# Placement of the late state-space build and state steps in the GpSimd engine's weight-split schedule

A Trainium2 kernel in raw Bass, reviewed for correctness before it was run.

## The reference

~~~python
import math
import jax, jax.numpy as jnp
from jax import lax
import numpy as np
D_MODEL = 1024
BATCH = 1
SEQ = 512
DEPTH = 2
N_A = DEPTH // 2
N_B = DEPTH - N_A
PLE_DIM = 256
SSM_WIDTH = D_MODEL
SSM_GROUP = 16
SSM_GROUPS = SSM_WIDTH // SSM_GROUP
SSM_STATE = 64
SSM_CHUNK = 128
DT_MIN = 0.001
DT_MAX = 0.1
HEAD_DIM = 64
V_DIM = 2 * HEAD_DIM
N_HEADS = D_MODEL // V_DIM
ATTN_WIDTH = N_HEADS * V_DIM
Q_BLOCK = 128
REL_BUCKETS = 32
REL_MAX_EXACT = REL_BUCKETS // 2
REL_MAX_DIST = 128
EPS = 1e-6
NEG_INF = -1e30
kernel_name = "yoco_s5_diffattn_hybrid"
def rmsnorm(x, g=None):
    xf = x.astype(jnp.float32)
    y = xf * lax.rsqrt(jnp.mean(xf * xf, axis=-1, keepdims=True) + EPS)
    if g is not None:
        y = y * g.astype(jnp.float32)
    return y.astype(x.dtype)
def cmul(ar, ai, br, bi):
    return ar * br - ai * bi, ar * bi + ai * br
def s5_scan(u, lam_re, lam_im, log_dt, b_re, b_im, c_re, c_im, d):
    f32 = jnp.float32
    bsz, seq, _ = u.shape
    uf = u.astype(f32).reshape(bsz, seq, SSM_GROUPS, SSM_GROUP)
    dt = jnp.exp(log_dt.astype(f32))[:, None]
    lr, li = lam_re.astype(f32), lam_im.astype(f32)
    mag = jnp.exp(lr * dt)
    ab_re, ab_im = mag * jnp.cos(li * dt), mag * jnp.sin(li * dt)
    den = lr * lr + li * li
    nr, ni = ab_re - 1.0, ab_im
    f_re = (nr * lr + ni * li) / den
    f_im = (ni * lr - nr * li) / den
    bb_re, bb_im = cmul(f_re[..., None], f_im[..., None], b_re.astype(f32), b_im.astype(f32))
    cr, ci = c_re.astype(f32), c_im.astype(f32)
    n_chunks = seq // SSM_CHUNK
    u_chunks = uf.reshape(bsz, n_chunks, SSM_CHUNK, SSM_GROUPS, SSM_GROUP).transpose(1, 0, 2, 3, 4)
    a_shape = (bsz, SSM_CHUNK, SSM_GROUPS, SSM_STATE)
    a_re = jnp.broadcast_to(ab_re, a_shape)
    a_im = jnp.broadcast_to(ab_im, a_shape)
    def combine(e1, e2):
        a1r, a1i, b1r, b1i = e1
        a2r, a2i, b2r, b2i = e2
        ar, ai = cmul(a2r, a2i, a1r, a1i)
        br, bi = cmul(a2r, a2i, b1r, b1i)
        return ar, ai, br + b2r, bi + b2i
    def chunk_step(carry, uc):
        h_re, h_im = carry
        bu_re = jnp.einsum('btgc,gpc->btgp', uc, bb_re)
        bu_im = jnp.einsum('btgc,gpc->btgp', uc, bb_im)
        pr, pi, sr, si = lax.associative_scan(combine, (a_re, a_im, bu_re, bu_im), axis=1)
        hr, hi = cmul(pr, pi, h_re[:, None], h_im[:, None])
        sr, si = sr + hr, si + hi
        y = jnp.einsum('btgp,gcp->btgc', sr, cr) - jnp.einsum('btgp,gcp->btgc', si, ci)
        return (sr[:, -1], si[:, -1]), y
    init = (jnp.zeros((bsz, SSM_GROUPS, SSM_STATE), f32), jnp.zeros((bsz, SSM_GROUPS, SSM_STATE), f32))
    _, ys = lax.scan(chunk_step, init, u_chunks)
    y = ys.transpose(1, 0, 2, 3, 4).reshape(bsz, seq, SSM_WIDTH)
    y = y + d.astype(f32) * uf.reshape(bsz, seq, SSM_WIDTH)
    return y.astype(u.dtype)
def ssm_layer(x, norm_g, w_in, lam_re, lam_im, log_dt, b_re, b_im, c_re, c_im, d, w_glu, w_out):
    h = rmsnorm(x, norm_g)
    u, z = jnp.split(h @ w_in, 2, axis=-1)
    y = jax.nn.gelu(s5_scan(u, lam_re, lam_im, log_dt, b_re, b_im, c_re, c_im, d))
    ga, gb = jnp.split(y @ w_glu, 2, axis=-1)
    y = ga * jax.nn.sigmoid(gb)
    return (y * jax.nn.silu(z)) @ w_out
def shared_kv(x, kv_norm_g, w_k, w_v, k_norm_g):
    bsz, seq, _ = x.shape
    h = rmsnorm(x, kv_norm_g)
    k = rmsnorm((h @ w_k).reshape(bsz, seq, N_HEADS, 2, HEAD_DIM), k_norm_g)
    v = (h @ w_v).reshape(bsz, seq, N_HEADS, V_DIM)
    return k, v
def rel_bucket(rel):
    n = jnp.maximum(rel, 0)
    nf = jnp.maximum(n, 1).astype(jnp.float32)
    large = REL_MAX_EXACT + (jnp.log(nf / REL_MAX_EXACT) / math.log(REL_MAX_DIST / REL_MAX_EXACT)
                             * (REL_BUCKETS - REL_MAX_EXACT)).astype(jnp.int32)
    large = jnp.minimum(large, REL_BUCKETS - 1)
    return jnp.where(n < REL_MAX_EXACT, n, large)
def diff_attn_layer(x, k, v, rel_bias, layer_idx, norm_g, w_in, q_norm_g,
                    lam_q1, lam_k1, lam_q2, lam_k2, subln_g, w_out):
    f32 = jnp.float32
    bsz, seq, _ = x.shape
    h = rmsnorm(x, norm_g)
    q, z = jnp.split(h @ w_in, 2, axis=-1)
    q = rmsnorm(q.reshape(bsz, seq, N_HEADS, 2, HEAD_DIM), q_norm_g)
    lam_init = 0.8 - 0.6 * math.exp(-0.3 * layer_idx)
    lam = (jnp.exp(jnp.sum(lam_q1.astype(f32) * lam_k1.astype(f32)))
           - jnp.exp(jnp.sum(lam_q2.astype(f32) * lam_k2.astype(f32))) + lam_init)
    n_blocks = seq // Q_BLOCK
    qb = q.reshape(bsz, n_blocks, Q_BLOCK, N_HEADS, 2, HEAD_DIM).transpose(1, 0, 2, 3, 4, 5)
    k_pos = jnp.arange(seq, dtype=jnp.int32)
    scale = HEAD_DIM ** -0.5
    table = rel_bias.astype(f32)
    def block(args):
        q_blk, blk = args
        q_pos = blk * Q_BLOCK + jnp.arange(Q_BLOCK, dtype=jnp.int32)
        rel = q_pos[:, None] - k_pos[None, :]
        bias = table[rel_bucket(rel)].transpose(2, 0, 1)
        s = jnp.einsum('bqhcd,bkhcd->bchqk', q_blk, k, preferred_element_type=f32) * scale + bias
        s = jnp.where(rel >= 0, s, NEG_INF)
        pm = jax.nn.softmax(s, axis=-1)
        attn = pm[:, 0] - lam * pm[:, 1]
        return jnp.einsum('bhqk,bkhe->bqhe', attn.astype(v.dtype), v)
    o = lax.map(block, (qb, jnp.arange(n_blocks, dtype=jnp.int32)))
    o = o.transpose(1, 0, 2, 3, 4).reshape(bsz, seq, N_HEADS, V_DIM)
    o = (rmsnorm(o, subln_g) * (1.0 - lam_init)).reshape(bsz, seq, ATTN_WIDTH)
    return (o * jax.nn.silu(z)) @ w_out
def per_layer_embed(x, p_i, w_proj, w_gate):
    return x + jax.nn.sigmoid(rmsnorm(x) @ w_gate) * (p_i @ w_proj)
def setup_inputs(seed: int = 0) -> dict:
    key = jax.random.key(seed)
    ks = iter(jax.random.split(key, 40))
    def nrm(shape, std):
        return jax.random.normal(next(ks), shape, jnp.float32) * std
    def gain(shape):
        return 1.0 + nrm(shape, 0.02)
    E, G, P, C = SSM_WIDTH, SSM_GROUPS, SSM_STATE, SSM_GROUP
    inp = {}
    inp['x'] = nrm((BATCH, SEQ, D_MODEL), 1.0)
    inp['p'] = nrm((DEPTH, BATCH, SEQ, PLE_DIM), 1.0)
    inp['a_norm_g'] = gain((N_A, D_MODEL))
    inp['a_w_in'] = nrm((N_A, D_MODEL, 2 * E), D_MODEL ** -0.5)
    inp['a_lam_re'] = -0.5 + nrm((N_A, G, P), 0.01)
    inp['a_lam_im'] = jnp.float32(math.pi) * jnp.arange(P, dtype=jnp.float32) + nrm((N_A, G, P), 0.01)
    inp['a_log_dt'] = jax.random.uniform(next(ks), (N_A, G), jnp.float32, math.log(DT_MIN), math.log(DT_MAX))
    inp['a_b_re'] = nrm((N_A, G, P, C), (2 * C) ** -0.5)
    inp['a_b_im'] = nrm((N_A, G, P, C), (2 * C) ** -0.5)
    inp['a_c_re'] = nrm((N_A, G, C, P), 0.5)
    inp['a_c_im'] = nrm((N_A, G, C, P), 0.5)
    inp['a_d'] = nrm((N_A, E), 1.0)
    inp['a_w_glu'] = nrm((N_A, E, 2 * E), E ** -0.5)
    inp['a_w_out'] = nrm((N_A, E, D_MODEL), E ** -0.5)
    inp['kv_norm_g'] = gain((D_MODEL,))
    inp['w_k'] = nrm((D_MODEL, N_HEADS * 2 * HEAD_DIM), D_MODEL ** -0.5)
    inp['w_v'] = nrm((D_MODEL, N_HEADS * V_DIM), D_MODEL ** -0.5)
    inp['k_norm_g'] = gain((HEAD_DIM,))
    inp['b_norm_g'] = gain((N_B, D_MODEL))
    inp['b_w_in'] = nrm((N_B, D_MODEL, N_HEADS * 2 * HEAD_DIM + ATTN_WIDTH), D_MODEL ** -0.5)
    inp['b_q_norm_g'] = gain((N_B, HEAD_DIM))
    inp['b_lam_q1'] = nrm((N_B, HEAD_DIM), 0.1)
    inp['b_lam_k1'] = nrm((N_B, HEAD_DIM), 0.1)
    inp['b_lam_q2'] = nrm((N_B, HEAD_DIM), 0.1)
    inp['b_lam_k2'] = nrm((N_B, HEAD_DIM), 0.1)
    inp['b_subln_g'] = gain((N_B, V_DIM))
    inp['b_w_out'] = nrm((N_B, ATTN_WIDTH, D_MODEL), ATTN_WIDTH ** -0.5)
    inp['rel_bias'] = nrm((REL_BUCKETS, N_HEADS), 0.5)
    inp['ple_w_proj'] = nrm((DEPTH, PLE_DIM, D_MODEL), 0.5 * PLE_DIM ** -0.5)
    inp['ple_w_gate'] = nrm((DEPTH, D_MODEL, D_MODEL), D_MODEL ** -0.5)
    return inp
def reference(x, p, a_norm_g, a_w_in, a_lam_re, a_lam_im, a_log_dt, a_b_re, a_b_im,
              a_c_re, a_c_im, a_d, a_w_glu, a_w_out, kv_norm_g, w_k, w_v, k_norm_g,
              b_norm_g, b_w_in, b_q_norm_g, b_lam_q1, b_lam_k1, b_lam_q2, b_lam_k2,
              b_subln_g, b_w_out, rel_bias, ple_w_proj, ple_w_gate):
    k = v = None
    for i in range(DEPTH):
        if i < N_A:
            j = i
            x = x + ssm_layer(x, a_norm_g[j], a_w_in[j], a_lam_re[j], a_lam_im[j], a_log_dt[j],
                              a_b_re[j], a_b_im[j], a_c_re[j], a_c_im[j], a_d[j], a_w_glu[j], a_w_out[j])
        else:
            if i == N_A:
                k, v = shared_kv(x, kv_norm_g, w_k, w_v, k_norm_g)
            j = i - N_A
            x = x + diff_attn_layer(x, k, v, rel_bias, i, b_norm_g[j], b_w_in[j], b_q_norm_g[j],
                                    b_lam_q1[j], b_lam_k1[j], b_lam_q2[j], b_lam_k2[j],
                                    b_subln_g[j], b_w_out[j])
        x = per_layer_embed(x, p[i], ple_w_proj[i], ple_w_gate[i])
    return x
_drawn_inputs = setup_inputs
def setup_inputs(seed=0):
    import zlib
    import numpy as np
    out = dict(_drawn_inputs(seed))
    spreads = {}
    factors = {'a_norm_g': 7.872,
     'a_lam_re': 8.0,
     'kv_norm_g': 5.733,
     'k_norm_g': 8.0,
     'b_norm_g': 5.893,
     'b_q_norm_g': 8.0,
     'b_lam_q1': 5.462,
     'b_lam_k1': 8.0,
     'b_subln_g': 8.0}
    for name, (base, spread) in spreads.items():
        noise = np.random.default_rng([zlib.crc32(name.encode()), seed]).standard_normal(out[name].shape)
        drawn = base * np.exp(spread * noise) if base else spread * noise
        out[name] = __import__('jax').numpy.asarray(drawn.astype(out[name].dtype))
    for name, factor in factors.items():
        out[name] = (out[name] * factor).astype(out[name].dtype)
    return out
~~~

## The kernel before

This version passed the check below.

Parts that the change does not touch are left out, as marked.

~~~python
import math
from contextlib import ExitStack
import numpy as np
import concourse.bass as bass
from concourse import mybir
F32 = mybir.dt.float32
F32R = mybir.dt.float32r
ACT = mybir.ActivationFunctionType
ALU = mybir.AluOpType
AX = mybir.AxisListType
P = 128
D = 1024
T = 512
KT = D // P
CH = 8
NC = T // CH
G = 64
GC = 16
ST = 64
GT = P // GC
PADJ = 2 * CH - 1
H = 8
HD = 64
QB = T // P
PLE = 256
PK = PLE // P
EPS = 1e-6
LAM_INIT = 0.8 - 0.6 * math.exp(-0.3 * 1)
NEG = -1e30
BUCKETS = 32
REV = 640
RAW, RING = 2, 4
C_ID, C_J1, C_J2, C_ONE, C_BLK, C_HOT = 0, P, 2 * P, 3 * P, 4 * P, 5 * P
C_SGN = C_HOT + REV
C_END = C_SGN + 1
V_AG, V_D, V_KVG, V_BG, V_QG, V_KG, V_SUB, V_ROWS = 0, 8, 16, 24, 32, 33, 34, 35
TWO_PI = 2 * math.pi
PI_A = 6.28125
PI_B = float(np.float32(np.round((TWO_PI - PI_A) * 2 ** 20) / 2 ** 20))
PI_C = float(np.float32(TWO_PI - PI_A - PI_B))
MAGIC = 12582912.0
S_IN, S_GLU, S_P0, S_OUT, S_G0, S_H, S_P1, S_BO, S_G1, S_END = (
    0, 16, 32, 34, 42, 50, 82, 84, 92, 100)
N_PAR = 4 + 4 + 3 + 1 + 1
T_MOVES = ((0, 128, 0), (32, 32, 0), (64, 32, 32), (96, 32, 64), (64, 64, 0), (96, 32, 0))
T_COPIES = len(T_MOVES)
# ... lines 47 to 54 left out
IN_ORDER = in_order()
SLAB_OF = {x: i for i, x in enumerate(IN_ORDER)}
# ... lines 57 to 64 left out
HEAD_ORDER = head_order()
# ... lines 66 to 70 left out
LEAD = 4
def build(nc, a, out):
    xd = nc.dram_tensor("xT_spill", (KT, P, T), F32, kind="Internal").ap()
    zd = nc.dram_tensor("gate_spill", (KT, P, T), F32, kind="Internal").ap()
    x1d = nc.dram_tensor("x1_spill", (KT, P, T), F32, kind="Internal").ap()
    ud = nc.dram_tensor("u_turn", (KT, P, T), F32, kind="Internal").ap()
    yd = nc.dram_tensor("y_turn", (KT, P, T), F32, kind="Internal").ap()
    bd = nc.dram_tensor("bias_rows", (H, P, REV), F32, kind="Internal").ap()
    def mk(name, shape, dt=F32):
        return nc.sbuf_tensor(name, shape, dt)
    with ExitStack() as keep:
        def sb(name, shape, dt=F32):
            return keep.enter_context(mk(name, shape, dt))
        def sem(name):
            return keep.enter_context(nc.semaphore(name))
# ... lines 86 to 91 left out
        VT = sb("VT", [P, V_ROWS])
        R = sb("R", [P, T])
# ... lines 94 to 100 left out
        with ExitStack() as s5:
            def sa(name, shape, dt=F32):
                return s5.enter_context(mk(name, shape, dt))
            Y = sa("Y", [P, KT, T])
            Pp = sa("Pp", [P, GT, PADJ, GC])
            Win = sa("Win", [P, GT, P])
            TT = sa("TT", [P, 2, GT, CH, GC])
            M = sa("M", [P, 2, GT, CH, GC])
# ... lines 109 to 119 left out
            U = sa("U", [P, 4, GT, NC])
# ... lines 121 to 174 left out
        bk = [keep.enter_context(nc.psum_tensor(f"bank{i}", [P, T], F32)) for i in range(8)]
# ... lines 176 to 228 left out
        def cmul(tt, link, A, B, t, dst, n, i, j):
# ... lines 230 to 232 left out
            A, B = A[:, 0:n, :], B[:, 0:n, :]
# ... lines 234 to 252 left out
        LR_, LI_, DT_, XR_, TH_, KQ_, RR_, SN_, SH_, CO_, MG_, T1_, T2_, FR_, FI_, DN_ = range(16)
        lam_v = view(yT, 448, [[64, 4], [1, 64]])
        block = keep.enter_context(nc.Block())
        @block.sync
        def _(sp):
            sent = [0]
            def slab_source(S):
                def w(t, c, n=P):
                    return t[:, c:c + n].rearrange("(k p) c -> p k c", p=P)
                if S < S_GLU:
                    kind, m = IN_ORDER[S]
                    return w(a["a_w_in"][0], m * P + (D if kind == "z" else 0))
                if S < S_P0:
                    m, half = divmod(S - S_GLU, 2)
                    return w(a["a_w_glu"][0], m * P + (0 if half else D))
                if S_H <= S < S_P1:
                    kind, m = HEAD_ORDER[S - S_H]
                    t = {"k": a["w_k"], "v": a["w_v"]}.get(kind, a["b_w_in"][0])
                    return w(t, m * P + (D if kind == "z" else 0))
                for base, end, t, c0, n in (
                        (S_P0, S_OUT, a["ple_w_proj"][0], 0, T), (S_OUT, S_G0, a["a_w_out"][0], 0, P),
                        (S_G0, S_H, a["ple_w_gate"][0], 0, P), (S_P1, S_BO, a["ple_w_proj"][1], 0, T),
                        (S_BO, S_G1, a["b_w_out"][0], 0, P), (S_G1, S_END, a["ple_w_gate"][1], 0, P)):
                    if base <= S < end:
                        return w(t, c0 + (S - base) * n, n)
            def slabs(upto):
                while sent[0] <= min(upto, S_END - 1):
                    S = sent[0]
                    after(sp, s.w_split, S - RAW + 1)
                    src = slab_source(S)
                    dst = raw[S % RAW][:].rearrange("p (k c) -> p k c", c=src.shape[2])
                    sp.dma_start(dst, src).then_inc(raw_in[S % RAW], 16)
                    sent[0] += 1
            def dma(dst, src, which=s.par_in):
                sp.dma_start(dst, src).then_inc(which, 16)
            sp.dma_start(cst[:], a["consts"]).then_inc(s.cst_in, 16)
            dma(view(yT, 2 * P, [[1, P]], p0=V_AG, np_=KT), a["a_norm_g"][0].rearrange("(k p) -> k p", p=P), s.ag_in)
            xv = a["x"][0].rearrange("(n s) d -> s n d", s=CH)
            for j in range(QB):
                for i in range(2):
                    sp.dma_start(xrow[i * NC:(i + 1) * NC, j * D:(j + 1) * D], xv[2 * j + i]).then_inc(s.x_in, 16)
            slabs(1)
            for i in range(2):
                for n, t in ((0, a["a_lam_re"][0]), (P, a["a_lam_im"][0])):
                    dma(view(yT, n + i * ST, [[1, ST]], np_=G), t)
                dma(view(yT, 2 * P + i * HD, [[1, HD]], p0=V_QG, np_=1), a["b_q_norm_g"])
                dma(view(yT, 2 * P + i * HD, [[1, HD]], p0=V_KG, np_=1), a["k_norm_g"].rearrange("(a n) -> a n", a=1))
            for r, t in ((V_D, a["a_d"][0]), (V_KVG, a["kv_norm_g"]), (V_BG, a["b_norm_g"][0])):
                dma(view(yT, 2 * P, [[1, P]], p0=r, np_=KT), t.rearrange("(k p) -> k p", p=P))
            dma(view(yT, 2 * P, [[1, P]], p0=V_SUB, np_=1), a["b_subln_g"])
            dma(view(yT, 384, [[1, G]]), bass.AP(a["a_log_dt"].tensor, 0, [[0, P], [1, G]]))
            for i, t in enumerate((a["a_c_re"][0], a["a_c_im"][0])):
                dma(view(M, i * ST, [[P, KT], [1, ST]]), t.rearrange("(k g) c p -> (g c) k p", k=KT), s.c_in)
            for i, t in enumerate((a["a_b_re"][0], a["a_b_im"][0])):
                dma(XB1[i * ST:(i + 1) * ST], t.rearrange("g p c -> p g c"), s.b_in)
            for i, n in enumerate(("b_lam_q1", "b_lam_k1", "b_lam_q2", "b_lam_k2")):
                dma(view(yT, 448 + i * 64, [[1, HD]]), bass.AP(a[n].tensor, 0, [[0, P], [1, HD]]), s.lamv_in)
            dma(small[0:BUCKETS, 8:16], a["rel_bias"], s.hot_in)
            for k in range(KT):
                sp.wait_ge(s.x_copied, k + 1)
                sp.dma_start(xd[k], x_cols[k]).then_inc(xs_out[k % 4], 16)
                if k == KT // 2:
                    slabs(3)
            slabs(4)
            def turn_u(m):
                sp.wait_ge(s.u_ev, m + 1)
                sp.dma_start(ud[m], uT[:, m % 4, :]).then_inc(s.u_out, 16)
                sp.wait_ge(s.u_out, 16 * (m + 1))
                after(sp, s.ssm_y, m - 3)
                v = ud[m].rearrange("(g c) (s n) -> s c g n", c=GC, s=CH)
                for i in range(CH):
                    sp.dma_start(U[i * GC:(i + 1) * GC, m % 4, :, :], v[i]).then_inc(u_in[m % 4], 16)
            def turn_y(m):
                sp.wait_ge(s.y_ev, m + 1)
                sp.dma_start(yd[m], ysb[:, m % 2, :]).then_inc(s.y_out, 16)
                sp.wait_ge(s.y_out, 16 * (m + 1))
                after(sp, s.gelu, m - 1)
                v = yd[m].rearrange("(t c) (g n) -> g c t n", c=GC, g=GT)
                for i in range(GT):
                    sp.dma_start(yT[i * GC:(i + 1) * GC, m % 2, :].rearrange("p (t n) -> p t n", t=CH),
                                 v[i]).then_inc(y_in[m % 2], 16)
            def spill_z(m):
                sp.wait_ge(s.zz, m + 1)
                sp.dma_start(zd[m], st[:, m % 2, :]).then_inc(z_out[m % 2], 16)
            for m in range(3):
                slabs(m + 4)
                if m == 2:
                    sp.wait_ge(s.rows_ev, 2)
                    sp.dma_start(bd[:, :, 0:T], view(p1, 0, [[0, P], [1, T]], np_=H)).then_inc(s.rows_out, 16)
                    sp.dma_start(bd[:, :, T:REV], view(p2, 0, [[0, P], [1, REV - T]], np_=H)).then_inc(s.rows_out, 16)
                turn_u(m)
            for m in range(KT + 1):
                slabs(min(2 * m + 8, S_GLU + 1))
                if m >= 1:
                    turn_y(m - 1)
                if m + 3 < KT:
                    turn_u(m + 3)
                if m < KT - 2:
                    spill_z(m)
            spill_z(KT - 2)
            spill_z(KT - 1)
            slabs(S_GLU + 4)
            sp.wait_ge(s.y_lo, KT)
            for i in range(2):
                sp.wait_ge(z_out[i], 16 * KT // 2)
            sp.dma_start(zz[:], zd.rearrange("k p t -> p k t")).then_inc(s.zz_in, 16)
            sp.dma_start(xT[:], xd.rearrange("k p t -> p k t")).then_inc(s.xT_in, 16)
            pv = a["p"][0, 0].rearrange("(n s) d -> s n d", s=CH)
            for j in range(QB):
                for i in range(2):
                    sp.dma_start(prow[i * NC:(i + 1) * NC, j, :], pv[2 * j + i]).then_inc(s.p_in, 16)
            for m in range(KT):
                slabs(S_G0 + m + 5)
                sp.wait_ge(s.x1, m + 1)
                sp.dma_start(x1d[m], tb[2][:, m % 2, :]).then_inc(x1_out[m % 2], 16)
            sp.wait_ge(s.rows_out, 32)
            for m in range(H):
                slabs(S_H + 4 * m + 3)
                if m < 2:
                    sp.wait_ge(s.h_ev, 1)
                else:
                    sp.wait_ge(s.sc_read, 2 * QB * (m - 1))
                src = bass.AP(bd.tensor, m * P * REV + P - 1, [[REV - 1, P], [1, T]])
                sp.dma_start(bias[:, m % 2, :], src).then_inc(bias_in[m % 2], 16)
            slabs(S_H + 33)
            sp.wait_ge(s.w_used, S_H + HEAD_ORDER.index(("v", H - 1)) + 1)
            sp.dma_start(prow2[:], a["p"][1, 0].rearrange("(j p) d -> p j d", p=P)).then_inc(s.p2_in, 16)
            slabs(S_H + 35)
            sp.wait_ge(s.w_used, S_P1)
            for i in range(2):
                sp.wait_ge(x1_out[i], 16 * KT // 2)
            sp.dma_start(x1b[:], x1d.rearrange("k p t -> p k t")).then_inc(s.x1_in, 16)
            ov = out[0].rearrange("(j p) d -> p j d", p=P)
            for m in range(KT):
                slabs(S_G1 + m)
            for m in range(KT):
                sp.wait_ge(s.out_ev, m + 1)
                sp.dma_start(ov[:, :, m * P:(m + 1) * P],
                             tc[3][:, m % 2, :].rearrange("p (j c) -> p j c", c=P)).then_inc(o_out[m % 2], 16)
            for i in range(2):
                sp.wait_ge(o_out[i], 16 * KT // 2)
        @block.gpsimd
        def _(pool):
            nc.gpsimd.memset(Pp[:], 0.0).then_inc(s.zeroed, 1)
            nc.gpsimd.memset(TT[:], 0.0).then_inc(s.zeroed, 1)
            nc.gpsimd.memset(r8x[:], 0.0).then_inc(s.zeroed, 1)
            nc.gpsimd.memset(epsc, EPS).then_inc(s.zeroed, 1)
            def split(S):
                pool.wait_ge(raw_in[S % RAW], 16 * (S // RAW + 1))
                after(pool, s.w_used, S - RING + 1)
                nc.gpsimd.tensor_scalar(whi[S % RING][:], raw[S % RAW][:], 1.0, 0.0, ALU.mult,
                                        ALU.add).then_inc(s.w_hi, 1)
                pool.wait_ge(s.w_hi, S + 1)
                nc.gpsimd.tensor_tensor(wlo[S % RING][:], raw[S % RAW][:], whi[S % RING][:].bitcast(F32),
                                        ALU.subtract).then_inc(s.w_split, 1)
            done = [0]
            def link(ins):
                done[0] += 1
                ins.then_inc(s.pool_step, 1)
                pool.wait_ge(s.pool_step, done[0])
            tmp4 = view(Y, 6 * T, [[P, GT], [GC, CH], [1, GC]])
            def build_m(m):
                tt = nc.gpsimd.tensor_tensor
                if m == 0:
                    pool.wait_ge(s.r8, 1)
                    pool.wait_ge(s.xc2, 2)
                    pool.wait_ge(s.x_T, KT)
                after(pool, s.ssm_y, m - 1)
                o = view(M, (m % 2) * D, [[P, GT], [GC, CH], [1, GC]])
                x1 = view(XC1, m * P, [[GC, GT], [0, CH], [1, GC]])
                x2 = view(XC2, m * P, [[GC, GT], [0, CH], [1, GC]])
                after(pool, s.m_built, m)
                link(tt(tmp4, x2, powers_of(pw[1], m, 1, 1), ALU.mult))
                link(tt(o, x1, powers_of(pw[0], m, 1, 1), ALU.mult))
                tt(o, o, tmp4, ALU.add).then_inc(s.m_built, 1)
            def state(m):
                pool.wait_ge(s.p_sw, 2 * (m + 1))
                nc.gpsimd.tensor_tensor(h[:, m % 2, :], p1[:], h[:, m % 2, :], ALU.add).then_inc(s.h, 1)
            def phases():
                tt, ts = nc.gpsimd.tensor_tensor, nc.gpsimd.tensor_scalar
                A, B = [view(Y, 6 * T + i * T, [[G, 4], [1, G]]) for i in range(2)]
                pool.wait_ge(s.summed, KT)
                pool.wait_ge(s.x_T, KT)
                pool.wait_ge(s.cosine, 1)
                pool.wait_ge(s.cst_in, 16)
                for t in (gt, ft):
                    link(nc.gpsimd.memset(t[0][:, 0, :], 1.0))
                    link(nc.gpsimd.memset(t[1][:, 0, :], 0.0))
                link(ts(gt[0][:, 1, :], pt(CO_), 1.0, 0.0, ALU.mult, ALU.add))
                link(ts(gt[1][:, 1, :], pt(SN_), cst[:, C_SGN:C_SGN + 1], 0.0, ALU.mult, ALU.add))
                for dst, i in ((2, 1), (3, 2), (1, 3)):
                    cmul(tt, link, A, B, gt, dst, 1, i, i)
                unit(tt, ts, link, A[:, 0, :], B[:, 0, :], gt)
                powers(tt, link, A, B, gt)
                nc.gpsimd.memset(view(w1, 0, [[1, T]]), 0.0).then_inc(s.phases, 1)
            phases_at = 5
            before = {7: [(build_m, 0)], 8: [(state, 0)]}
            for m in range(KT - 3):
                before[2 * m + 9] = [(build_m, m + 1)]
                before[2 * m + 10] = [(state, m + 1)]
            before[S_GLU + 2] = [(state, KT - 3), (build_m, KT - 2), (state, KT - 2), (build_m, KT - 1),
                                 (state, KT - 1)]
            for S in range(S_END):
                if S == phases_at:
                    phases()
                for part, m in before.get(S, ()):
                    part(m)
                split(S)
        @block.tensor
        def _(pe):
            mm = nc.tensor.matmul
            def exact(dst, wh, wl, xh, xl, first, last):
                mm(dst, wh, xh, start=first, stop=False)
                mm(dst, wh, xl, start=False, stop=False)
                return mm(dst, wl, xh, start=False, stop=last)
            def dense(S, xh, xl, b, ready, before=0, beside=None, tiles=range(KT)):
                pe.wait_ge(s.w_split, S + 1)
                for k in tiles:
                    for r in ready:
                        pe.wait_ge(r, before + k + 1)
                    c = slice(k * P, (k + 1) * P)
                    last = exact(ps(b), whi[S % RING][:, c], wlo[S % RING][:, c], xh[:, k, :], xl[:, k, :],
                                 k == 0, k == KT - 1)
                    if k == KT - 1:
                        last.then_inc(s.w_used, 1)
                    if beside:
                        beside(k)
            def turn(b, src, np_=P, n=P, o=0):
                return nc.tensor.transpose(bk[b][0:n, o:o + np_], src, ident[0:np_, 0:np_])
            def sum_squares(b, sq, k, done, before=0):
                pe.wait_ge(done, before + k + 1)
                mm(ps(b), cst[:, C_ONE:C_ONE + P], sq, start=k == 0, stop=k == KT - 1).then_inc(s.summed, 1)
            def square_sum(b, t, n):
                pe.wait_ge(s.acc, n)
                mm(ps(b), cst[:, C_ONE:C_ONE + P], t[:], start=True, stop=True).then_inc(s.summed, 1)
            pe.wait_ge(s.cst_in, 16)
            pe.wait_ge(s.ag_in, 16)
            turn(4, view(yT, 2 * P, [[1, P]], np_=KT), np_=KT, o=3 * P).then_inc(s.ag_T, 1)
            for k in range(KT + 2):
                if k < KT:
                    after(pe, s.x_copied, k - 3)
                    if k == 0:
                        pe.wait_ge(s.x_in, 32 * QB)
                    for j in range(QB):
                        last = turn(k % 4, xrow[:, j * D + k * P:j * D + (k + 1) * P], o=j * P)
                    last.then_inc(s.x_T, 1)
                if k >= 2:
                    sum_squares(7, (w1, w2)[k % 2][:], k - 2, s.x_sq)
            pe.wait_ge(s.par_in, 16 * N_PAR)
            pe.wait_ge(s.ag, 1)
            turn(4, view(yT, 0, [[1, P]], np_=G), np_=G)
            turn(4, view(yT, P, [[1, P]], np_=G), np_=G, o=ST)
            turn(4, view(yT, 2 * P, [[1, P]], np_=V_ROWS), np_=V_ROWS, o=P).then_inc(s.par_T, 1)
            after(pe, s.x_copied, KT)
            dense(SLAB_OF["u", 0], hi0, lo0, 0, (s.x_hi, s.x_lo))
            pe.wait_ge(s.c_in, 32)
            for k in range(KT):
                last = turn(5 + k // 4, view(M, k * P, [[1, P]]), o=(k % 4) * P)
            last.then_inc(s.c_T, 1)
            pe.wait_ge(s.b_in, 32)
            for i in range(2):
                last = mm(ps(2 + i), cst[:, C_J1:C_J1 + P], view(XB1, i * T, [[1, T]]), start=True, stop=True)
            last.then_inc(s.xb2_mm, 1)
            dense(SLAB_OF["u", 1], hi0, lo0, 1, ())
            pe.wait_ge(s.xc1, 2)
            for i in range(2):
                last = mm(ps(5 + i), cst[:, C_J2:C_J2 + P], view(XC1, i * T, [[1, T]]), start=True, stop=True)
            last.then_inc(s.xc2_mm, 1)
            pe.wait_ge(s.u_ev, 1)
            dense(SLAB_OF["u", 2], hi0, lo0, 0, ())
            pe.wait_ge(s.xb1, 2)
            pe.wait_ge(s.xc2, 2)
            for i in range(2):
                last = mm(ps(5 + i), cst[:, C_J1:C_J1 + P], view(XB1, i * T, [[1, T]]), start=True, stop=True)
            last.then_inc(s.xb2_mm, 1)
            pe.wait_ge(s.u_ev, 2)
            dense(SLAB_OF["z", 0], hi0, lo0, 1, ())
            pe.wait_ge(s.par_read, 1)
            pe.wait_ge(s.hot, 1)
            mm(bk[4][0:H, 0:T], small[0:BUCKETS + 1, 8:16], cst[0:BUCKETS + 1, C_HOT:C_HOT + T],
               start=True, stop=True)
            pe.wait_ge(s.r_ln, 1)
            mm(bk[7][0:H, 0:REV - T], small[0:BUCKETS + 1, 8:16], cst[0:BUCKETS + 1, C_HOT + T:C_HOT + REV],
               start=True, stop=True).then_inc(s.rows_mm, 1)
            def turn_weights(m):
                pe.wait_ge(s.p_built, m + 1)
                after(pe, s.win, 2 * m)
                for g in range(GT):
                    last = turn(2 + g // 4, view(Pp, g * PADJ * GC, [[1, P]]), o=(g % 4) * P)
                last.then_inc(s.p_T, 1)
            def t_ready(m):
                after(pe, s.t_built, T_COPIES * m)
            def ssm_t(m, g):
                for i in range(2):
                    last = mm(ps(4, GC, (2 * g + i) * GC), view(Pp, g * PADJ * GC + (1 - i) * GC, [[1, P]]),
                              XC1[:, m * GT + g, :], start=True, stop=True)
                if g == GT - 1:
                    last.then_inc(s.t_mm, 1)
            def in_ready(m):
                pe.wait_ge(s.win, 2 * (m + 1))
                pe.wait_ge(u_in[m % 4], 16 * CH * (m // 4 + 1))
                after(pe, s.rot, m - 1)
            def ssm_in(m, g):
                last = mm(ps(5 + m % 2, NC, g * NC), Win[:, g, :], U[:, m % 4, g, :], start=True, stop=True)
                if g == GT - 1:
                    last.then_inc(s.ssm_w, 1)
            def ssm_out(m):
                pe.wait_ge(s.h, m + 1)
                pe.wait_ge(s.t_built, T_COPIES * (m + 1))
                pe.wait_ge(s.m_built, m + 1)
                after(pe, s.y_ev, m)
                for g in range(GT):
                    o = ps(7, NC, g * NC)
                    mm(o, view(TT, (m % 2) * D + g * P, [[1, P]]), U[:, m % 4, g, :], start=True, stop=False)
                    last = mm(o, view(M, (m % 2) * D + g * P, [[1, P]]), h[:, m % 2, g * NC:(g + 1) * NC],
                              start=False, stop=True)
                last.then_inc(s.ssm_y, 1)
            def project_in(S, beside=None):
                kind, m = IN_ORDER[S - 2]
                pe.wait_ge(s.u_ev if kind == "u" else s.z_ev, m + 1)
                dense(S, hi0, lo0, S % 2, (), beside=beside)
            turn_weights(0)
            pe.wait_ge(s.rows_ev, 2)
            for g in range(GT):
                ssm_t(0, g)
            in_ready(0)
            for g in range(GT):
                ssm_in(0, g)
            turn_weights(1)
            for m in range(KT):
                if m >= 2:
                    ssm_out(m - 1)
                for i, (part, ready) in enumerate(((ssm_t, t_ready), (ssm_in, in_ready))):
                    if m + 1 < KT:
                        ready(m + 1)
                    beside = (lambda g, part=part: part(m + 1, g)) if m + 1 < KT else None
                    if m + 3 < KT:
                        project_in(2 * m + 4 + i, beside)
                    elif beside:
                        for g in range(GT):
                            beside(g)
                    if m == 1 and i == 0:
                        ssm_out(0)
                if m + 2 < KT:
                    turn_weights(m + 2)
            project_in(S_GLU - 2)
            ssm_out(KT - 1)
            project_in(S_GLU - 1)
            def turn_p(rows, src, arrived, b):
                pe.wait_ge(arrived, rows)
                if arrived is s.p2_in:
                    pe.wait_ge(s.h_ev, len(HEAD_ORDER) - 2)
                    pe.wait_ge(s.v_lo, H)
                for k in range(PK):
                    for j in range(QB):
                        last = turn(b[k], src[:, j, k * P:(k + 1) * P], o=j * P)
                last.then_inc(s.pT, 1)
            for m in range(KT):
                if m < 2:
                    pe.wait_ge(s.z_ev, KT)
                else:
                    pe.wait_ge(s.glu_tanh, m - 1)
                    pe.wait_ge(s.glu_y, m - 1)
                dense(S_GLU + 2 * m, hi0, lo0, 2 * (m % 2), (s.y_hi, s.y_lo) if m == 0 else ())
                dense(S_GLU + 2 * m + 1, hi0, lo0, 2 * (m % 2) + 1, ())
                if m == 3:
                    turn_p(16 * 8, prow, s.p_in, (4, 5))
            def project(S, ph, pl, b, n):
                pe.wait_ge(s.w_split, S + 1)
                pe.wait_ge(s.p_hi, n)
                pe.wait_ge(s.p_lo, n)
                for o in range(4):
                    for k in range(PK):
                        c = slice(k * T + o * P, k * T + (o + 1) * P)
                        last = exact(ps(b + o), whi[S % RING][:, c], wlo[S % RING][:, c], ph[:, k, :],
                                     pl[:, k, :], k == 0, k == PK - 1)
                last.then_inc(s.w_used, 1)
            project(S_P0, phi, plo, 4, PK)
            pe.wait_ge(s.glu_tanh, KT)
            pe.wait_ge(s.glu_y, KT)
            project(S_P0 + 1, phi, plo, 0, PK)
            for m in range(KT):
                if m < 2:
                    pe.wait_ge(s.pr_ev, 4)
                else:
                    pe.wait_ge(s.xa, m - 1)
                dense(S_OUT + m, hi1, lo1, 4 + m % 2, (s.glu_hi, s.glu_lo) if m == 0 else ())
            for m in range(KT):
                pe.wait_ge(*((s.xa, KT - 1 + m) if m < 2 else (s.g_ev, m - 1)))
                dense(S_G0 + m, hi0, lo0, 4 + m % 2, (s.xa_hi, s.xa_lo) if m == 0 else ())
                if m == 0:
                    square_sum(6, acc, KT - 1)
            def project_head(e):
                kind, m = HEAD_ORDER[e]
                if e == 0:
                    pe.wait_ge(s.pr_ev, KT)
                else:
                    after(pe, s.h_ev, e - 1)
                if e == len(HEAD_ORDER) - 1:
                    pe.wait_ge(s.p_lo, 2 * PK)
                xh, xl = (hi1, lo1) if kind in "kv" else (hi2, lo2)
# ... lines 654 to 711 left out
            def project_p2(i):
                S = S_P1 + i
# ... lines 714 to 773 left out
        def _(act):
# ... lines 775 to 877 left out
            gate(KT - 1)
            act.wait_ge(s.w_used, S_GLU)
            for k in range(KT):
                if k == KT - 1:
# ... lines 882 to 887 left out
            for m in range(KT + 1):
                if m < KT:
                    act.wait_ge(s.w_used, S_GLU + 2 * m + 1)
                    after(act, s.glu_y, m - 1)
                    if m == 0:
# ... lines 893 to 1028 left out
        def _(dve):
            v = nc.vector
            tt, ts, stt, cp = v.tensor_tensor, v.tensor_scalar, v.scalar_tensor_tensor, v.tensor_copy
            MUL, ADD, SUB = ALU.mult, ALU.add, ALU.subtract
# ... lines 1033 to 1073 left out
            def u_out(m):
                S = SLAB_OF["u", m]
# ... lines 1076 to 1134 left out
            def phase_table(m):
# ... lines 1136 to 1138 left out
                C, S_, A, B = view(Ct, 0, o), view(St, 0, o), view(tmp, 0, o), view(tmp, T, o)
# ... lines 1140 to 1150 left out
            def rotate(m):
                cut = [[NC, GT], [1, NC - 1]]
                A, B = view(w1, 1, cut), view(w2, 0, cut)
                C, S_ = view(Ct, 1, cut), view(St, 1, cut)
# ... lines 1155 to 1172 left out
            def gate(m):
                S = SLAB_OF["z", m]
# ... lines 1175 to 1187 left out
            A, B = [view(tmp, i * T, [[G, 4], [1, G]]) for i in range(2)]
# ... lines 1189 to 1220 left out
            tt(cols(lo0, KT - 1), cols(Y, KT - 1), cols(hi0, KT - 1).bitcast(F32), SUB).then_inc(s.y_lo, 1)
            def add_squares(m, to, sq, ready, before, done):
                if m > 0:
                    dve.wait_ge(ready, before + m + 1)
                    after(dve, s.acc, done + m - 1)
                    tt(to[:], to[:], sq[:, m % 2, :], ADD).then_inc(s.acc, 1)
            for m in range(KT):
                dve.wait_ge(s.w_used, S_GLU + 2 * m + 2)
                dve.wait_ge(s.glu_tanh, m + 1)
                y = tb[0][:, m % 2, :]
# ... lines 1231 to 1398 left out
_INS = ["x", "p", "a_norm_g", "a_w_in", "a_lam_re", "a_lam_im", "a_log_dt", "a_b_re", "a_b_im", "a_c_re",
# ... lines 1400 to 1424 left out
def kernel(**inputs):
# ... lines 1426 to 1429 left out
    for name in _INS + ["consts"]:
        v = constants() if name == "consts" else np.ascontiguousarray(inputs[name])
        arrays[f"in_{name}"] = v
        args[name] = nc.dram_tensor(f"in_{name}", v.shape, mybir.dt.from_np(v.dtype), kind="ExternalInput").ap()
    out = nc.dram_tensor("out_x", (1, T, D), F32, kind="ExternalOutput").ap()
# ... lines 1435 to 1438 left out
~~~

## The change

GpSimd interleaves the weight-slab splits with the state-space work through the table `before`, which maps a slab number to the parts that run ahead of its split. The change brings the closing group of parts (the states of the last three tiles and the `M` builds of the last two) forward by one slab. The tensor engine should then find its last `h` and `M` operands sooner, while the splits for the first GLU slabs follow directly behind.

~~~diff
--- before.py
+++ after.py
@@ -449,9 +449,9 @@
             before = {7: [(build_m, 0)], 8: [(state, 0)]}
             for m in range(KT - 3):
                 before[2 * m + 9] = [(build_m, m + 1)]
                 before[2 * m + 10] = [(state, m + 1)]
-            before[S_GLU + 2] = [(state, KT - 3), (build_m, KT - 2), (state, KT - 2), (build_m, KT - 1),
+            before[S_GLU + 1] = [(state, KT - 3), (build_m, KT - 2), (state, KT - 2), (build_m, KT - 1),
                                  (state, KT - 1)]
             for S in range(S_END):
                 if S == phases_at:
                     phases()
~~~

## The check

The check is the build for the chip, then a run in the instruction-level simulator with its race detector on. The run must end, and the outputs must be finite and agree with the reference within bounds. The ways it can end:

A. it passes
B. a data race: two accesses to the same memory (SBUF, PSUM or DRAM) that nothing orders, a PSUM bank conflict among them
C. a semaphore race: a wait that different increments can meet, or an increment or clear that is not ordered with a wait and can change what the wait sees
D. deadlock or hang: instructions wait on each other for ever, whether the build finds the cycle, the simulator stops, or the run times out
E. NaN or inf turns up in an output or on the way
F. wrong values: finite, but they differ from the reference by more than the check allows
G. a read of memory that was never written or still holds another tile's data, or an access out of bounds
H. the build refuses the kernel: no space, an operand or instruction that the hardware rules do not allow, or a check of the builder such as low-precision accumulation
I. the chip stops the program with an error

## The review, before the run

The edit changes a dictionary key, so the first job is to expand `before` with KT = 8 and S_GLU = 16.

**Table before the change.**
- The literal gives 7: build 0 and 8: state 0.
- The loop `for m in range(KT - 3)` runs m = 0..4. `before[2 * m + 9]` puts builds 1..5 at 9, 11, 13, 15, 17. `before[2 * m + 10]` puts states 1..5 at 10, 12, 14, 16, 18.
- The old assignment to key S_GLU + 2 = 18 replaced `[(state, 5)]` with a list that itself begins with `(state, KT - 3)`, which is state 5. Nothing was lost: builds 0..7 and states 0..7 each ran once.

**Table after the change.**
- Key S_GLU + 1 = 17 already holds `[(build_m, 5)]`. The assignment replaces it, and the new list holds state 5, build 6, state 6, build 7, state 7.
- Build 5 is therefore scheduled nowhere.
- Key 18 keeps the loop's `[(state, 5)]`, so state 5 is scheduled a second time after state 7.

**`s.m_built`, the place that deserves least trust.**
- In the code shown, only the last line of `build_m` increments it, once per call. Builds 0..4 run at keys 7, 9, 11, 13, 15, so the count is 5 when GpSimd reaches S = 17.
- There, state 5 waits for `s.p_sw` at 12. The input matmuls it depends on, `ssm_in(5, g)`, run beside slab 13 on the tensor engine, and that slab is already split. It passes.
- Build 6 first runs `after(pool, s.ssm_y, m - 1)`, which needs 5. `ssm_out(4)` needs `h` at 5 and `m_built` at 5, and both are met by states and builds 0..4.
- Build 6 then runs `after(pool, s.m_built, m)` with m = 6. The count is 5, and the only engine that can raise it is GpSimd, which is now waiting. The definition of `after` is left out, but its other uses (`S - RAW + 1`, `S - RING + 1`) fit "wait for at least n when n is positive".

**The other engines.**
- The tensor engine at m = 6 calls `ssm_out(5)`, whose `pe.wait_ge(s.m_built, m + 1)` also needs 6. It stops there.
- Splits 17 onwards never run, so `w_split` stays at 17. The sync engine's `slabs` stops on `after(sp, s.w_split, S - RAW + 1)`, and the GLU and everything after it never start.
- The hang does not rest on the self-wait alone. Seven builds can raise `m_built` to 7 at most, while `ssm_out(7)` needs 8.

**Checked and found safe up to the stop.**
- State 5 now runs before split 17 instead of after it. It reads `p1` and updates `h[:, 1, :]` behind `pool.wait_ge(s.p_sw, 2 * (m + 1))`, as before. No new access is left unordered.
- Moving the group by one slab would not by itself starve the tensor engine. The input projections use slabs 0..15, and all of these, with slab 16, are split before key 17 is reached.
- `whi`/`wlo` reuse at split 17 would need `w_used` of 14. The ring rule is unchanged.
- `M` is double-buffered on m % 2, and `after(pool, s.ssm_y, m - 1)` still guards each build that runs.
- `tmp4` in `Y` is still serialised by `link` and `m_built`.
- `phases()` at S = 5 is untouched.
- No shape, dtype, PSUM bank or operand rule changes, so the build should accept the instructions.

**Wrong values, as an alternative.** The second state 5 would add `p1` into `h[:, 1, :]` again and raise `s.h` to 9. A missing build 5 would leave `ssm_out(5)` with the wrong `M`. Both lie beyond the stop, because the waits on `m_built` catch the missing build first.

Chances: A 2%, B 1%, C 1%, D 94%, E 0%, F 1%, G 1%, H 0%, I 0%.

Forecast: D.

## The result

The version deadlocked.

~~~text
DeadlockException: Deadlock detected!
simulate(): machine quiescent with 10 timeline(s) still parked — deadlock:
  core 0 I-2084: parked on SemWait { wait: SyncWait { sync_type: semaphore, id: 154, ant_name: Some("m_built"), wait_mode: sem_ge_imm, wait_value: Some(6), wait_reg: None }, receive_overhead_ns: 12 }
  core 0 I-300: parked on SemWait { wait: SyncWait { sync_type: semaphore, id: 161, ant_name: Some("y_ev"), wait_mode: sem_ge_imm, wait_value: Some(6), wait_reg: None }, receive_overhead_ns: 0 }
  core 0 I-5701: parked on SemWait { wait: SyncWait { sync_type: semaphore, id: 160, ant_name: Some("ssm_y"), wait_mode: sem_ge_imm, wait_value: Some(6), wait_reg: None }, receive_overhead_ns: 4 }
  core 0 I-7031: parked on SemWait { wait: SyncWait { sync_type: semaphore, id: 247, ant_name: Some("y_in1"), wait_mode: sem_ge_imm, wait_value: Some(384), wait_reg: None }, receive_overhead_ns: 7 }
  core 0 I-7033: parked on DeviceAcquire { device: Engine { engine: DVE, component: WAIT_STAGE }, role: OTHER, parts: DeviceParts { mask: 65535, mode: 0 } }
  core 0 I-810: parked on SemWait { wait: SyncWait { sync_type: semaphore, id: 154, ant_name: Some("m_built"), wait_mode: sem_ge_imm, wait_value: Some(6), wait_reg: None }, receive_overhead_ns: 35 }
  core 0 I-812: parked on DeviceAcquire { device: Engine { engine: Pool, component: WAIT_STAGE }, role: OTHER, parts: DeviceParts { mask: 65535, mode: 0 } }
  core 0 I-814: parked on DeviceAcquire { device: Engine { engine: Pool, component: WAIT_STAGE }, role: OTHER, parts: DeviceParts { mask: 65535, mode: 0 } }
  core 0 I-816: parked on DeviceAcquire { device: Engine { engine: Pool, component: WAIT_STAGE }, role: OTHER, parts: DeviceParts { mask: 65535, mode: 0 } }
  core 0 I-818: parked on DeviceAcquire { device: Engine { engine: Pool, component: WAIT_STAGE }, role: OTHER, parts: DeviceParts { mask: 65535, mode: 0 } }
  Core 0: PL waits for an instruction of its own.
  Core 0: PL is stuck at I-810 (TensorTensor, kernel.py:425): m_built (Sem154) is 5 and must be >= 6. PL I-814 (TensorTensor, kernel.py:427) would add 1, but comes 2 instructions after this wait, on the same engine; 1 more instruction would add to it.
  Core 0: ACT is stuck at I-5701 (EventSemaphore, just before kernel.py:861): ssm_y (Sem160) is 5 and must be >= 6. PE I-2100 (Matmult, kernel.py:567) would add 1, but comes 16 instructions after I-2084, where PE is stuck; 2 more instructions would add to it.
[cut]
~~~

## The repair

A later version passed the same check. Against the failing version:

~~~diff
--- before.py
+++ after.py
@@ -441,23 +441,22 @@
                 link(ts(gt[0][:, 1, :], pt(CO_), 1.0, 0.0, ALU.mult, ALU.add))
                 link(ts(gt[1][:, 1, :], pt(SN_), cst[:, C_SGN:C_SGN + 1], 0.0, ALU.mult, ALU.add))
                 for dst, i in ((2, 1), (3, 2), (1, 3)):
                     cmul(tt, link, A, B, gt, dst, 1, i, i)
                 unit(tt, ts, link, A[:, 0, :], B[:, 0, :], gt)
                 powers(tt, link, A, B, gt)
                 nc.gpsimd.memset(view(w1, 0, [[1, T]]), 0.0).then_inc(s.phases, 1)
             phases_at = 5
             before = {7: [(build_m, 0)], 8: [(state, 0)]}
-            for m in range(KT - 3):
+            for m in range(KT - 4):
                 before[2 * m + 9] = [(build_m, m + 1)]
                 before[2 * m + 10] = [(state, m + 1)]
-            before[S_GLU + 1] = [(state, KT - 3), (build_m, KT - 2), (state, KT - 2), (build_m, KT - 1),
-                                 (state, KT - 1)]
+            before[S_GLU + 1] = [(part, m) for m in range(KT - 3, KT) for part in (build_m, state)]
             for S in range(S_END):
                 if S == phases_at:
                     phases()
                 for part, m in before.get(S, ()):
                     part(m)
                 split(S)
         @block.tensor
         def _(pe):
             mm = nc.tensor.matmul
~~~

## Why

**The fault.** `before` is a plain dictionary, so assigning to a key replaces whatever list it held. With KT = 8, the loop `for m in range(KT - 3)` runs m = 0..4. Its last trip writes `[(build_m, 5)]` at key 17 and `[(state, 5)]` at key 18.

In the passing version the closing list went to S_GLU + 2 = 18. It overwrote `[(state, 5)]`, but it began with `(state, KT - 3)`, which is state 5, so nothing was lost. The change moves the list to S_GLU + 1 = 17. There it overwrites build 5, which it does not contain. Key 18 is no longer overwritten, so state 5 is scheduled a second time.

**Order of events on GpSimd.**
- Builds 0..4 run at keys 7, 9, 11, 13 and 15. Each ends in one `.then_inc(s.m_built, 1)`, so the count is 5.
- At S = 17, state 5 runs and then build 6 begins. Its `after(pool, s.m_built, m)` asks for 6.
- In code order the wait stands on the first multiply of the build. The increment stands on the closing add, two instructions later on the same engine.

The tool reports this: I-810 at kernel.py:425 is stuck because `m_built` "is 5 and must be >= 6", and I-814 at line 427 "comes 2 instructions after this wait, on the same engine". It adds "1 more instruction would add to it". Five done, I-814 and one more make seven builds in all, not eight.

**The other engines.**
- The tensor engine is parked at I-2084, also on `m_built` >= 6. This is `ssm_out(5)`, first in trip m = 6, with `pe.wait_ge(s.m_built, m + 1)`. The increment it needs lies behind I-810 on GpSimd.
- `ssm_y` therefore stays at 5, with `ssm_out` 0..4 finished. ACT waits for 6. The tool places the increment at I-2100, after I-2084 on the tensor engine.
- A wait for `y_ev` >= 6 matches `turn_y(5)` on the sync engine.
- A wait for `y_in1` >= 384 matches the third odd tile: `turn_y` issues 8 DMAs of 16, and 3 × 128 = 384. That is tile 5 again.

**The repair.** Two edits do the work, and both are needed.
- The new list at key 17, `[(part, m) for m in range(KT - 3, KT) for part in (build_m, state)]`, expands to build 5, state 5, build 6, state 6, build 7, state 7. This puts build 5 back, so the sixth increment of `m_built` stands ahead of build 6's wait for it, and the count can reach 8 for `ssm_out(7)`.
- `range(KT - 4)` ends the loop at key 16. Key 18 is then never written, and the second state 5 is gone.

With the new bound but the old list, build 5 would still be missing and the same wait would hang (not run). With the new list but the old bound, state 5 would run again after split 17, adding `p1` into `h[:, 1, :]` once more and raising `s.h` to 9 (not run).

This is a cure. No wait or increment was loosened, and the parts run in the same sequence as in the version that passed. Only split 17 has moved, from between build 5 and state 5 to after the whole group. Nothing else in the diff changes.

**Not settled.** The body of `after` is left out, though the reported threshold of 6 fits "wait for at least n". What the second state 5 would have done was never reached. No timing is shown, so whether the earlier slab helps is unknown.

## On a chip

Yes: the chip would hang too, because GpSimd takes its instructions in order and waits for an increment that stands later in its own stream. This rests on the code, on the Trainium skill's page "PSUM — Partial Sum Buffer", which calls the GpSimd queue strict FIFO, and on its page "Debugging Trainium Hangs", which names an unsatisfiable set of semaphore waits as a cause of hangs. No run on a chip is shown.

## The review in hindsight

The forecast was right. The deciding step was to expand `before` into real keys, which showed that "Key S_GLU + 1 = 17 already holds `[(build_m, 5)]`", and then to count `m_built` to 5 against build 6's wait for 6. The tool reports the same two numbers.

One secondary step was wrong: "The sync engine's `slabs` stops on `after(sp, s.w_split, S - RAW + 1)`". The thresholds were not worked out. In that phase `slabs(min(2 * m + 8, S_GLU + 1))` goes no further than slab 17, which asks for `w_split` of 17 - 2 + 1 = 16. The count was 17, so the wait passes. The sync engine goes on to `turn_y(5)` and stops at `sp.wait_ge(s.y_ev, m + 1)` with 6, which matches the parked wait on `y_ev`. The outcome is unaffected, but the chain from the tensor engine to the sync engine runs through `y_ev`, not through the slab ring.

## What to carry to other kernels

When a schedule is held in a dictionary and a key in it changes, expand the whole table with real numbers before and after. Look for an entry that the new assignment replaces and for an old entry that it used to replace. Then count each part: here one part vanished and another appeared twice from a one-character edit. Compare the number of scheduled increments of each semaphore with the highest wait on it, including waits on the engine that makes the increments.
